# A change to a kernel

A Trainium2 kernel in raw Bass. Each change is traced through the code before it is run; then its result is given, and at the end why.

## The inputs

From the reference program:

~~~python
D_MODEL = 1024
BATCH = 1
SEQ = 1024
DEPTH = 1
CHUNK = 64
Q_BLOCK = 128
HEAD_DIM = 64
A_HEADS = 4
A_VDIM = 2 * HEAD_DIM
B_HEADS = 8
B_LEFT_CHUNKS = 8
B_BAND = (B_LEFT_CHUNKS + 1) * CHUNK
B_REL_CLIP = 128
C_HEADS = 8
T5_BUCKETS = 32
T5_MAX_DIST = 2048
N_BRANCH = 3
A_QK_W = A_HEADS * 2 * HEAD_DIM
A_V_W = A_HEADS * A_VDIM
B_W = B_HEADS * HEAD_DIM
C_W = C_HEADS * HEAD_DIM
IN_WIDTH = 2 * A_QK_W + A_V_W + 3 * B_W + 3 * C_W + C_HEADS + N_BRANCH * D_MODEL
D_FF = -(-8 * D_MODEL // (3 * 256)) * 256
RMS_EPS = 1e-6
NEG_INF = -1e30
kernel_name = "hybrid_gated_diff_band_forget_block"
_drawn_inputs = setup_inputs
def setup_inputs(seed: int = 0) -> dict:
    key = jax.random.key(seed)
    ks = jax.random.split(key, 20)
    f32 = jnp.float32
    nrm = lambda k, shape, s: jax.random.normal(k, shape, f32) * s
    return {
        "x": nrm(ks[0], (BATCH, SEQ, D_MODEL), 1.0),
        "norm_mix_g": 1.0 + nrm(ks[1], (DEPTH, D_MODEL), 0.05),
        "w_in": nrm(ks[2], (DEPTH, D_MODEL, IN_WIDTH), D_MODEL ** -0.5),
        "b_forget": jax.random.uniform(ks[3], (DEPTH, C_HEADS), f32, 2.0, 6.0),
        "diff_lambda": nrm(ks[4], (DEPTH, 4, HEAD_DIM), 0.1),
        "diff_subln_g": 1.0 + nrm(ks[5], (DEPTH, A_VDIM), 0.05),
        "t5_table": nrm(ks[6], (T5_BUCKETS, A_HEADS), 0.5),
        "b_rel_table": nrm(ks[7], (DEPTH, B_REL_CLIP + CHUNK, B_HEADS), 0.5),
        "w_br_a": nrm(ks[8], (DEPTH, A_V_W, D_MODEL), A_V_W ** -0.5),
        "w_br_b": nrm(ks[9], (DEPTH, B_W, D_MODEL), B_W ** -0.5),
        "w_br_c": nrm(ks[10], (DEPTH, C_W, D_MODEL), C_W ** -0.5),
        "w_out": nrm(ks[11], (DEPTH, D_MODEL, D_MODEL), D_MODEL ** -0.5),
        "norm_ffn_g": 1.0 + nrm(ks[12], (DEPTH, D_MODEL), 0.05),
        "w_gate_up": nrm(ks[13], (DEPTH, D_MODEL, 2 * D_FF), D_MODEL ** -0.5),
        "w_down": nrm(ks[14], (DEPTH, D_FF, D_MODEL), D_FF ** -0.5),
        "final_norm_g": 1.0 + nrm(ks[15], (D_MODEL,), 0.05),
    }
def setup_inputs(seed=0):
    import zlib
    import numpy as np
    out = dict(_drawn_inputs(seed))
    spreads = {}
    factors = {'diff_lambda': 50.801}
    for name, (base, spread) in spreads.items():
        noise = np.random.default_rng([zlib.crc32(name.encode()), seed]).standard_normal(out[name].shape)
        drawn = base * np.exp(spread * noise) if base else spread * noise
        out[name] = __import__('jax').numpy.asarray(drawn.astype(out[name].dtype))
    for name, factor in factors.items():
        out[name] = (out[name] * factor).astype(out[name].dtype)
    return out
~~~

## The kernel

This version passes the check below. Parts that the changes do not touch are left out, as marked.

~~~python
import math
from contextlib import ExitStack
import numpy as np
import concourse.bass as bass
from concourse import mybir
F32 = mybir.dt.float32
F32R = mybir.dt.float32r
ALU = mybir.AluOpType
ACT = mybir.ActivationFunctionType
AX = mybir.AxisListType
P = 128
D = 1024
T = 1024
KT = D // P
TT = T // P
HALF = 512
CHUNK = 64
HD = 64
A_HEADS, B_HEADS, C_HEADS = 4, 8, 8
BR_W = 512
# ... lines 21 to 37 left out
A_SPAN = T
B_SPAN = BAND_TILES * P
A_VEC = A_SPAN + P - 1
B_VEC = B_SPAN + P - 1
# ... lines 42 to 57 left out
PIECE_K = 2
GROUP_PIECES = KT // PIECE_K
# ... lines 60 to 78 left out
    unit = UPB * b + du + 2 * it
# ... lines 80 to 82 left out
    return dict(unit=unit, local=local, step=STEPS * unit, chunks=chunks, turns=turns,
                banks=chunks + V_CHUNKS * unit)
def build(nc, x, norm_mix_g, w_in, b_forget, diff_lambda, diff_subln_g, t5_table, b_rel_table,
          w_br_a, w_br_b, w_br_c, w_out, norm_ffn_g, w_gate_up, w_down, final_norm_g,
          t5_onehot, rel_onehot, out):
    scratch = dict(
        bias_a=nc.dram_tensor("bias_a_scratch", (A_HEADS, P, A_VEC), F32, kind="Internal").ap(),
        bias_b=nc.dram_tensor("bias_b_scratch", (B_HEADS, P, B_VEC), F32, kind="Internal").ap(),
        neg_c=nc.dram_tensor("neg_c_scratch", (C_HEADS, T), F32, kind="Internal").ap(),
# ... lines 92 to 94 left out
    w_in_k = w_in[0].rearrange("(k p) n -> p k n", p=P)
    with ExitStack() as whole:
        sb = lambda name, shape, dt=F32: whole.enter_context(nc.sbuf_tensor(name, shape, dt))
        keep = dict(
            h_hi=sb("h_hi", [P, KT, T], F32R), h_lo=sb("h_lo", [P, KT, T], F32R),
            ident=sb("ident", [P, P]), ident_r=sb("ident_r", [P, P], F32R),
            causal_r=sb("causal_r", [P, P], F32R),
            c_col=sb("c_col", [P, TT * C_HEADS]), neg_lam=sb("neg_lam", [P, 1]),
            gain_mix=sb("gain_mix", [P, KT]), gain_sub=sb("gain_sub", [P, 1]),
            gain_ffn=sb("gain_ffn", [P, KT]),
            w_raw=sb("w_raw", [P, 2, KT, P]),
            w_hi=sb("w_hi", [P, 2, KT, P], F32R), w_lo=sb("w_lo", [P, 2, KT, P], F32R),
        )
        ps = whole.enter_context(nc.psum_tensor("ps", [P, 8 * HALF], F32))
# ... lines 109 to 111 left out
        with ExitStack() as late:
            merged = late.enter_context(nc.sbuf_tensor("merged", [P, KT * T], F32))
            keep["act_hi"] = late.enter_context(nc.sbuf_tensor("act_hi", [P, BR_K, T], F32R))
            keep["act_lo"] = late.enter_context(nc.sbuf_tensor("act_lo", [P, BR_K, T], F32R))
            block_merge(nc, ps, keep, scratch, merged, w_in_k, (w_br_a, w_br_b, w_br_c), w_out)
            block_ffn(nc, ps, keep, merged, x_tiles, w_out, w_gate_up, w_down, final_norm_g, out)
def bank(ps, n, width=HALF, rows=P):
    return ps[0:rows, n * HALF:n * HALF + width]
def three_passes(nc, out, w_hi, w_lo, x_hi, x_lo, first, last):
    nc.tensor.matmul(out, w_hi, x_hi, start=first, stop=False)
    nc.tensor.matmul(out, w_hi, x_lo, start=False, stop=False)
    return nc.tensor.matmul(out, w_lo, x_hi, start=False, stop=last)
def block_norm(nc, ps, keep, scratch, x_tiles, norm_mix_g, w_in_k, b_forget, diff_lambda, diff_subln_g,
               t5_table, b_rel_table, norm_ffn_g, t5_onehot, rel_onehot):
    h_hi, h_lo, ident = keep["h_hi"], keep["h_lo"], keep["ident"]
    with ExitStack() as ctx:
        sb = lambda name, shape, dt=F32: ctx.enter_context(nc.sbuf_tensor(name, shape, dt))
        sem = lambda name: ctx.enter_context(nc.semaphore(name))
        x_all = sb("x_all", [P, TT, D])
        junk = sb("square_out", [P, 2, D])
        ssq, mean, root, inv, tmp = (sb(n, [P, TT]) for n in ("ssq", "mean", "root", "inv", "newton"))
        rstd = sb("rstd", [P, TT])
        wf, wf_hi, wf_lo = sb("wf", [P, KT, 8]), sb("wf_hi", [P, KT, 8], F32R), sb("wf_lo", [P, KT, 8], F32R)
        bf = sb("bf", [C_HEADS, 1])
        lam_in, lam_prod, lam_dot = sb("lam_in", [P, 4 * HD]), sb("lam_prod", [P, 2, HD]), sb("lam_dot", [P, 2])
        lam_exp = sb("lam_exp", [P, 2])
        mask = sb("mask", [P, P])
        t5, t5_hot, t5_vec = sb("t5", [T5_BUCKETS, A_HEADS]), sb("t5_hot", [T5_BUCKETS, A_VEC]), sb("t5_vec", [A_HEADS, A_VEC])
        rel = sb("rel", [P, 2, B_HEADS])
        rel_hot, rel_vec = sb("rel_hot", [P, 2, B_VEC]), sb("rel_vec", [B_HEADS, B_VEC])
# ... lines 142 to 147 stand in the diff
        scaled, turned, h_hi_done, h_lo_done = sem("x_scaled"), sem("x_turned"), sem("h_hi_done"), sem("h_lo_done")
        made, consts = sem("pool_made"), sem("consts_done")
        vec_ready, vec_out, bias_stored = sem("bias_vec_ready"), sem("bias_vec_out"), sem("bias_stored")
        wf_split, wf_high = sem("wf_split"), sem("wf_high")
        logit, z_done, na_done, ex_done, lg_done, lf_done, cum_done = (sem(n) for n in
# ... lines 153 to 159 left out
        def _(sp):
            sp.dma_start(t5[:, :], t5_table).then_inc(tables_loaded, 16)
            sp.dma_start(t5_hot[:, :], t5_onehot).then_inc(tables_loaded, 16)
            sp.dma_start(rel[:, 0, :], b_rel_table[0][0:P, :]).then_inc(tables_loaded, 16)
            sp.dma_start(rel[0:REL_ROWS - P, 1, :], b_rel_table[0][P:REL_ROWS, :]).then_inc(tables_loaded, 16)
            sp.dma_start(rel_hot[:, 0, :], rel_onehot[0:P, :]).then_inc(tables_loaded, 16)
# ... lines 166 to 171 stand in the diff
            sp.wait_ge(neg_done, 1)
            sp.dma_start(scratch["neg_c"], ncum[:, :]).then_inc(c_stored, 16)
            sp.wait_ge(c_stored, 16)
            sp.wait_ge(bias_stored, 32)
        @block.gpsimd
        def _(pool):
            nc.gpsimd.memset(ident[:, :], 0.0).then_inc(made, 1)
            nc.gpsimd.memset(mask[:, :], 0.0).then_inc(made, 1)
            nc.gpsimd.memset(ones[:, :], 1.0).then_inc(made, 1)
            pool.wait_ge(made, 3)
            nc.gpsimd.affine_select(out=ident[:, :], in_=ident[:, :], compare_op=ALU.not_equal, fill=1.0,
# ... lines 183 to 188 stand in the diff
                act.dma_start(keep["gain_mix"][:, :], norm_mix_g[0].rearrange("(k p) -> p k", p=P)).then_inc(small_loaded, 16)
                act.dma_start(keep["gain_ffn"][:, :], norm_ffn_g[0].rearrange("(k p) -> p k", p=P)).then_inc(small_loaded, 16)
                act.dma_start(keep["gain_sub"][:, :], diff_subln_g[0].rearrange("(p a) -> p a", a=1)).then_inc(small_loaded, 16)
                act.dma_start(wf[:, :, :], w_in_k[:, :, FORGET_COL:FORGET_COL + C_HEADS]).then_inc(small_loaded, 16)
                act.dma_start(bf[:, :], b_forget[0].rearrange("(p a) -> p a", a=1)).then_inc(small_loaded, 16)
# ... lines 194 to 213 stand in the diff
                act.wait_ge(logit, half + 1)
                nc.scalar.activation(z[:, half * HALF:(half + 1) * HALF], bank(ps, 4 + half, rows=C_HEADS), ACT.Identity,
                                     bias=bf[:, :]).then_inc(z_done, 1)
# ... lines 217 to 221 left out
        def _(dve):
# ... lines 223 to 227 left out
            for n, (lo, hi) in enumerate(a_cuts):
                dve.wait_ge(vec_ready, n + 1)
                nc.vector.tensor_copy(t5_vec[:, lo:hi], bank(ps, n, hi - lo, A_HEADS)).then_inc(vec_out, 1)
            for n, (lo, hi) in enumerate(b_cuts):
                dve.wait_ge(vec_ready, len(a_cuts) + n + 1)
                nc.vector.tensor_copy(rel_vec[:, lo:hi], bank(ps, 4 + n, hi - lo, B_HEADS)).then_inc(vec_out, 1)
            dve.wait_ge(wf_high, 1)
            nc.vector.tensor_tensor(wf_lo[:, :, :], wf[:, :, :], wf_hi[:, :, :].bitcast(F32), ALU.subtract).then_inc(wf_split, 1)
            dve.wait_ge(small_loaded, 96)
            for j in range(2):
                nc.vector.tensor_tensor_reduce(
                    out=lam_prod[:, j, :], in0=lam_in[:, 2 * j * HD:(2 * j + 1) * HD],
                    in1=lam_in[:, (2 * j + 1) * HD:(2 * j + 2) * HD], scale=1.0, scalar=0.0,
                    op0=ALU.mult, op1=ALU.add, accum_out=lam_dot[:, j:j + 1]).then_inc(lam_dots, 1)
            dve.wait_ge(made, 5)
            nc.vector.tensor_copy(keep["ident_r"][:, :], ident[:, :]).then_inc(consts, 1)
            nc.vector.tensor_copy(keep["causal_r"][:, :], mask[:, :]).then_inc(consts, 1)
            link(nc.vector.tensor_scalar(keep["gain_sub"][:, :], keep["gain_sub"][:, :], 1.0 - LAM_INIT, None, ALU.mult))
            for half in range(2):
                c = slice(4 * half, 4 * half + 4)
                dve.wait_ge(squared, 4 * half + 4)
                nc.vector.tensor_scalar(mean[:, c], ssq[:, c], 1.0 / D, EPS, ALU.mult, ALU.add).then_inc(mean_done, 1)
                dve.wait_ge(mean_done, half + 1)
                dve.wait_ge(root_done, half + 1)
# ... lines 252 to 263 stand in the diff
            dve.wait_ge(z_done, 2)
            nc.vector.scalar_tensor_tensor(out=na[:, :], in0=z[:, :], scalar=-1.0, in1=z[:, :], op0=ALU.mult, op1=ALU.min).then_inc(na_done, 1)
            dve.wait_ge(lg_done, 1)
            nc.vector.scalar_tensor_tensor(out=lf[:, :], in0=z[:, :], scalar=0.0, in1=lg[:, :], op0=ALU.min, op1=ALU.subtract).then_inc(lf_done, 1)
            dve.wait_ge(lf_done, 1)
            nc.vector.tensor_tensor_scan(cum[:, :], ones[:, :], lf[:, :], 0.0, ALU.mult, ALU.add).then_inc(cum_done, 1)
            dve.wait_ge(cum_done, 1)
            nc.vector.tensor_scalar(ncum[:, :], cum[:, :], -1.0, None, ALU.mult).then_inc(neg_done, 1)
            dve.wait_ge(c_turned, 1)
            nc.vector.tensor_copy(keep["c_col"][:, :], bank(ps, 6, TT * C_HEADS)).then_inc(c_out, 1)
        @block.tensor
        def _(pe):
            pe.wait_ge(tables_loaded, 96)
            for n, (lo, hi) in enumerate(a_cuts):
                nc.tensor.matmul(bank(ps, n, hi - lo, A_HEADS), t5[:, :], t5_hot[:, lo:hi], start=True, stop=True).then_inc(vec_ready, 1)
            for n, (lo, hi) in enumerate(b_cuts):
                nc.tensor.matmul(bank(ps, 4 + n, hi - lo, B_HEADS), rel[:, 0, :], rel_hot[:, 0, lo:hi], start=True, stop=False)
                nc.tensor.matmul(bank(ps, 4 + n, hi - lo, B_HEADS), rel[0:REL_ROWS - P, 1, :], rel_hot[0:REL_ROWS - P, 1, lo:hi],
# ... lines 282 to 304 stand in the diff
                                           cum[:, i * P:(i + 1) * P], ident[0:C_HEADS, 0:C_HEADS])
            last.then_inc(c_turned, 1)
def newton_rstd(nc, link, rstd, mean, root, inv, tmp):
    link(nc.vector.reciprocal(inv, root))
    link(nc.vector.tensor_tensor(tmp, inv, inv, ALU.mult))
    link(nc.vector.tensor_tensor(tmp, tmp, mean, ALU.mult))
    link(nc.vector.tensor_scalar(tmp, tmp, -0.5, 1.5, ALU.mult, ALU.add))
    link(nc.vector.tensor_tensor(rstd, inv, tmp, ALU.mult))
def block_attention(nc, ps, keep, scratch, w_in_k, w_br_b):
    h_hi, h_lo, ident = keep["h_hi"], keep["h_lo"], keep["ident"]
    with ExitStack() as ctx:
        sb = lambda name, shape, dt=F32: ctx.enter_context(nc.sbuf_tensor(name, shape, dt))
        sem = lambda name: ctx.enter_context(nc.semaphore(name))
        q_st = sb("q_stack", [P, 2, 2, T], F32R)
        k_st = sb("k_stack", [P, 2, 4, T], F32R)
        v_st = sb("v_split", [P, 2, TT, 2 * P], F32R)
        v_fm = sb("v_feature_major", [P, T])
        probs = sb("probs", [P, 4, T])
        bias = sb("bias", [P, 2, 2, T])
        pt_hi, pt_lo = sb("probs_t_hi", [P, 4, HALF], F32R), sb("probs_t_lo", [P, 4, HALF], F32R)
        w_raw, w_hi, w_lo = keep["w_raw"], keep["w_hi"], keep["w_lo"]
        heads = sb("heads_out", [P, 2, TT, P])
# ... lines 327 to 329 left out
        w_loaded = [sem("w_loaded0"), sem("w_loaded1")]
        w_hi_done, w_split = sem("w_hi_done"), sem("w_split")
        proj_ready, proj_hi, proj_out = sem("proj_ready"), sem("proj_hi"), sem("proj_out")
# ... lines 333 to 337 left out
        probs_ready, rinv_ready, ratio_ready, mixed = sem("probs_ready"), sem("rinv_ready"), sem("ratio_ready"), sem("maps_mixed")
        turned, turned_hi, turned_out = sem("chunk_turned"), sem("chunk_hi"), sem("chunk_out")
        pv_chunk, o_low_ready, o_out = sem("pv_chunk"), sem("o_low_ready"), sem("o_out")
# ... lines 341 to 347 stand in the diff
        @block.sync
        def _(sp):
            def load_slab(w):
# ... lines 351 to 358 stand in the diff
                dst = bias[:, unit % 2, :, :]
                if b == 0:
                    src = bass.AP(scratch["bias_a"].tensor, u * P * A_VEC + P - 1, [[A_VEC - 1, P], [0, 2], [1, A_SPAN]])
                elif b == 1:
                    dst = bias[:, unit % 2, :, T - B_SPAN:T]
                    src = bass.AP(scratch["bias_b"].tensor, 2 * u * P * B_VEC + P - 1,
                                  [[B_VEC - 1, P], [P * B_VEC, 2], [1, B_SPAN]])
                else:
                    src = bass.AP(scratch["neg_c"].tensor, 2 * u * T, [[0, P], [T, 2], [1, T]])
                sp.dma_start(dst, src).then_inc(bias_loaded[unit % 2], 16)
            def shift_k(unit):
                sp.wait_ge(proj_out, 6 * unit + 2)
                buf = k_st[:, unit % 2, :, :].bitcast(F32)
                sp.dma_start(buf[HD:P, 0:2, :], buf[0:HD, 0:2, :]).then_inc(k_shifted, 16)
                sp.dma_start(buf[0:HD, 2:4, :], buf[HD:P, 2:4, :]).then_inc(k_shifted, 16)
            def store_heads(unit):
                b, u = divmod(unit, UPB)
                sp.wait_ge(o_out, counts(b, 0, u)["turns"] + UNIT_TURNS[b])
# ... lines 377 to 386 stand in the diff
                if unit >= 1:
                    store_heads(unit - 1)
                if unit >= 2:
                    sp.wait_ge(heads_stored, 16 * (unit - 1))
                    sp.sem_inc(heads_free, 1)
                if unit + 1 < UNITS:
                    load_slab(3 * unit + 4)
                    load_bias(unit + 1)
                    shift_k(unit + 1)
                    load_slab(3 * unit + 5)
                if unit + 2 < UNITS:
                    load_slab(3 * unit + 6)
            sp.wait_ge(w_split, LAST_SLAB)
            sp.dma_start(w_raw[:, 0, :, :], w_in_k[:, :, GATE_COL + D:GATE_COL + D + P]).then_inc(w_loaded[0], 16)
            sp.wait_ge(w_split, LAST_SLAB + 1)
            sp.dma_start(w_raw[:, 1, 0:BR_K, :], w_br_b[0].rearrange("(k p) n -> p k n", p=P)[:, :, 0:P]).then_inc(w_loaded[1], 16)
# ... lines 403 to 405 left out
        def _(pool):
# ... lines 407 to 415 left out
                pool.wait_ge(bias_masked, unit + 1)
            def split_lo(w, end=KT):
                pool.wait_ge(w_hi_done, w + 1)
# ... lines 419 to 426 stand in the diff
            for unit in range(UNITS):
                if unit < UNITS - 1:
                    split_lo(3 * unit + 4)
                    mask(unit + 1)
                    split_lo(3 * unit + 5)
                    if unit < UNITS - 2:
                        split_lo(3 * unit + 6)
            split_lo(LAST_SLAB + 1)
            split_lo(LAST_SLAB + 2, BR_K)
        @block.scalar
        def _(act):
            def split_hi(w, slot, pair):
# ... lines 439 to 454 stand in the diff
                    dst = v_st[:, par, 4 * lc:4 * lc + 4, 0:P]
                    src = turn_bank[lc % 2].rearrange("p (t f) -> p t f", t=4)
                else:
                    dst = v_st[:, par, 4 * lc:4 * lc + 4, :].rearrange("p t (m x f) -> p t m x f", m=2, x=2)[:, :, :, 0, :]
                    src = turn_bank[lc % 2].rearrange("p (t m f) -> p t m f", t=4, m=2)
                nc.scalar.activation(dst, src, ACT.Copy).then_inc(turned_hi, 1)
            def exp(b, c, s):
                i, m = divmod(s, 2)
# ... lines 463 to 467 left out
                nc.scalar.activation(probs[:, s % 4, 0:n], probs[:, s % 4, 0:n], ACT.Exp, scale=-1.0,
                                     bias=(shift if b == 2 else neg_max)[:, s % 4:s % 4 + 1],
                                     accum_out=rowsum[:, s % 4:s % 4 + 1]).then_inc(probs_ready, 1)
            def chunks_hi(b, c, s):
                done = chunks_through(b, s - 1)
                for j, size in enumerate(chunks_of(b, s // 2)):
                    lc = done + j
                    act.wait_ge(turned, c["banks"] + (V_CHUNKS + lc + 1))
                    if lc >= 4:
                        act.wait_ge(pv_chunk, c["chunks"] + (lc - 3))
                    nc.scalar.activation(pt_hi[:, lc % 4, 0:size * P], turn_bank[lc % 2][:, 0:size * P], ACT.Copy).then_inc(turned_hi, 1)
            def o_low_part(b, c, s):
                turn = turns_of(b).index(s)
                width, col = (P, 2 * (s // 2 % 2)) if b == 0 else (HD, s % 4)
                act.wait_ge(pv_chunk, c["chunks"] + chunks_through(b, s))
                act.wait_ge(rinv_ready, c["turns"] + (turn + 1))
                nc.scalar.activation(o_low[:, turn % 2, 0:width], pv_bank[:, width:2 * width], ACT.Copy,
                                     scale=rinv[:, col:col + 1]).then_inc(o_low_ready, 1)
            def unit_body(b, it, du, project=True, split_next=True):
# ... lines 487 to 493 left out
                for s in range(STEPS + 2):
# ... lines 495 to 502 left out
                    if project and s in SPLIT_AT[b] and (SPLIT_AT[b][s] < 3 or split_next):
                        j = SPLIT_AT[b][s]
# ... lines 505 to 512 stand in the diff
            project_out(0, 2, 0)
            project_out(0, 3, 0)
            split_hi(3, 1, 1)
            project_out(0, 4, 0)
            project_out(0, 5, 0)
            for b in range(2):
                with act.Fori(0, UPB // 2) as it:
                    unit_body(b, it, 0)
                    unit_body(b, it, 1)
# ... lines 522 to 524 left out
            act.wait_ge(proj_ready, 6 * UNITS)
            for slot, end in enumerate((KT, BR_K)):
                act.wait_ge(w_loaded[slot], 8 * LAST_SLAB + 24)
                nc.scalar.activation(w_hi[:, slot, 0:end, :], w_raw[:, slot, 0:end, :], ACT.Copy).then_inc(w_hi_done, 1)
            unit_body(2, 1, 1, project=False)
# ... lines 530 to 550 stand in the diff
                dve.wait_ge(turned_hi, c["banks"] + (lc + 1))
                if b == 0:
                    hi, lo = (v_st[:, par, 4 * lc:4 * lc + 4, x * P:(x + 1) * P] for x in range(2))
                    src = turn_bank[lc % 2].rearrange("p (t f) -> p t f", t=4)
                else:
                    both = v_st[:, par, 4 * lc:4 * lc + 4, :].rearrange("p t (m x f) -> p t m x f", m=2, x=2)
                    hi, lo = (both[:, :, :, x, :] for x in range(2))
                    src = turn_bank[lc % 2].rearrange("p (t m f) -> p t m f", t=4, m=2)
                nc.vector.tensor_tensor(lo, src, hi.bitcast(F32), ALU.subtract).then_inc(turned_out, 1)
            def read_scores(b, c, s):
                i, m = divmod(s, 2)
                n = tiles_of(b, i)[1] * P
                col = slice(s % 4, s % 4 + 1)
                dve.wait_ge(scores_ready, c["step"] + (s + 1))
                if s >= 4:
                    dve.wait_ge(turned, c["banks"] + (V_CHUNKS + chunks_through(b, s - 4 if b else s - 3)))
                if b < 2:
                    dve.sem_inc(scores_seen, 1)
                window = bias[:, c["par"], m, 0:n] if b == 2 else bias[:, c["par"], m, T - n:T]
                nc.vector.tensor_tensor_reduce(out=probs[:, s % 4, 0:n], in0=scores[m][:, 0:n], in1=window, scale=-1.0,
                                               scalar=3.0e38, op0=ALU.add, op1=ALU.min,
                                               accum_out=neg_max[:, col]).then_inc(scores_read, 1)
                if b == 2:
                    h = 2 * c["local"] + m
                    c_q = keep["c_col"][:, i * C_HEADS + h:i * C_HEADS + h + 1]
                    dve.wait_ge(scores_read, c["step"] + (s + 1))
                    nc.vector.tensor_scalar(shift[:, col], neg_max[:, col], c_q, c_q, ALU.subtract, ALU.add).then_inc(shift_ready, 1)
            def chunks_low(b, c, s):
                done = chunks_through(b, s - 1)
                for j, size in enumerate(chunks_of(b, s // 2)):
                    lc = done + j
                    dve.wait_ge(turned_hi, c["banks"] + (V_CHUNKS + lc + 1))
                    nc.vector.tensor_tensor(pt_lo[:, lc % 4, 0:size * P], turn_bank[lc % 2][:, 0:size * P],
                                            pt_hi[:, lc % 4, 0:size * P].bitcast(F32), ALU.subtract).then_inc(turned_out, 1)
# ... lines 585 to 587 left out
            def mix_maps(c, i):
# ... lines 589 to 593 left out
                nc.vector.tensor_scalar(ratio[:, i % 2:i % 2 + 1], rowsum[:, q:q + 1], rinv[:, q + 1:q + 2],
                                        keep["neg_lam"][:, :], ALU.mult, ALU.mult).then_inc(ratio_ready, 1)
                dve.wait_ge(ratio_ready, c["turns"] + (i + 1))
                nc.vector.scalar_tensor_tensor(out=probs[:, q, 0:n], in0=probs[:, q + 1, 0:n], scalar=ratio[:, i % 2:i % 2 + 1],
                                               in1=probs[:, q, 0:n], op0=ALU.mult, op1=ALU.add).then_inc(mixed, 1)
            def o_out_part(b, c, s):
# ... lines 600 to 606 left out
                nc.vector.scalar_tensor_tensor(out=heads[:, c["par"], i, at:at + width], in0=pv_bank[:, 0:width],
                                               scalar=rinv[:, col:col + 1], in1=o_low[:, turn % 2, 0:width],
                                               op0=ALU.mult, op1=ALU.add).then_inc(o_out, 1)
# ... lines 610 to 646 left out
        def _(pe):
            def piece(unit, n, slot):
                g, part = divmod(n, GROUP_PIECES)
                j = g // 2
# ... lines 651 to 660 stand in the diff
            def score(b, c, s):
                i, m = divmod(s, 2)
                par = c["par"]
                first, n = tiles_of(b, i)
                if s == 0:
                    pe.wait_ge(proj_out, 6 * c["unit"] + 4)
# ... lines 667 to 669 left out
                q = q_st[:, par, m, i * P:(i + 1) * P]
                for at in range(0, n * P, HALF):
                    w = min(HALF, n * P - at)
                    keys = slice(first * P + at, first * P + at + w)
                    diagonal = b == 2 and at + w == n * P
                    dst = scores[m][:, at:at + w]
                    nc.tensor.matmul(dst, q, k_st[:, par, 2 * m, keys], start=True, stop=False)
                    last = nc.tensor.matmul(dst, q, k_st[:, par, 2 * m + 1, keys], start=False, stop=not diagonal)
# ... lines 678 to 681 left out
            def turn_v(c):
                pe.wait_ge(proj_out, 6 * c["unit"] + 6)
                for lc in range(V_CHUNKS):
                    for j in range(4):
                        last = nc.tensor.transpose(turn_bank[lc % 2][:, j * P:(j + 1) * P],
                                                   v_fm[:, (4 * lc + j) * P:(4 * lc + j + 1) * P], ident[:, :])
                    last.then_inc(turned, 1)
            def turn_probs(b, c, s):
                done = chunks_through(b, s - 1)
                i = s // 2
                if b == 0:
                    pe.wait_ge(mixed, c["turns"] + (i + 1))
                    src = probs[:, 2 * (i % 2), :]
                else:
                    pe.wait_ge(probs_ready, c["step"] + (s + 1))
                    src = probs[:, s % 4, :]
                tile = 0
                for j, size in enumerate(chunks_of(b, i)):
# ... lines 700 to 705 left out
                    last.then_inc(turned, 1)
            def times_v(b, c, s):
# ... lines 708 to 715 left out
                for j, size in enumerate(chunks_of(b, i)):
                    lc = done + j
                    pe.wait_ge(turned_out, c["banks"] + (V_CHUNKS + lc + 1))
                    for x in range(size):
                        v = v_st[:, c["par"], first + tile, at:at + width]
                        nc.tensor.matmul(pv_bank[:, 0:width], pt_hi[:, lc % 4, x * P:(x + 1) * P], v,
                                         start=tile == 0, stop=False)
                        last = nc.tensor.matmul(pv_bank[:, 0:width], pt_lo[:, lc % 4, x * P:(x + 1) * P], v,
# ... lines 724 to 726 left out
            def unit_body(b, it, du, project=True):
# ... lines 728 to 730 left out
                def next_pieces(n):
                    if project:
                        for _ in range(n):
                            slab = done[0] // (2 * GROUP_PIECES)
# ... lines 735 to 741 left out
                for s in range(STEPS + 1):
                    if s + 2 < STEPS:
                        score(b, c, s + 2)
                    if s in turns:
                        turn_probs(b, c, s)
# ... lines 747 to 753 stand in the diff
                    unit_body(b, it, 0)
                    unit_body(b, it, 1)
            unit_body(2, 0, 0)
# ... lines 757 to 759 left out
def block_merge(nc, ps, keep, scratch, merged, w_in_k, w_br, w_out):
    h_hi, h_lo, ident = keep["h_hi"], keep["h_lo"], keep["ident"]
    with ExitStack() as ctx:
        sb = lambda name, shape, dt=F32: ctx.enter_context(nc.sbuf_tensor(name, shape, dt))
        sem = lambda name: ctx.enter_context(nc.semaphore(name))
        o_in = sb("heads_in", [P, TT, BR_W])
        o_hi = [sb("o_hi", [P, BR_K, T], F32R), keep["act_hi"]]
        o_lo = [sb("o_lo", [P, BR_K, T], F32R), keep["act_lo"]]
        g_raw, g_hi, g_lo = (keep[n][:, 0, :, :] for n in ("w_raw", "w_hi", "w_lo"))
        b_raw, b_hi, b_lo = (keep[n][:, 1, 0:BR_K, :] for n in ("w_raw", "w_hi", "w_lo"))
        sig, prod = sb("gate_sigmoid", [P, 2, HALF]), sb("gated", [P, 2, HALF])
        o_tile = sb("heads_tile", [P, BR_W])
        sq = sb("sub_square", [P, TT * P])
        ssq, mean, root, inv, tmp, rstd = (sb("sub_" + n, [P, TT * A_HEADS]) for n in ("ssq", "mean", "root", "inv", "tmp", "rstd"))
        o_loaded = [sem(f"o_loaded{t}") for t in range(TT)]
        g_loaded, g_high, g_split = sem("gate_w_loaded"), sem("gate_w_hi"), sem("gate_w_split")
        b_loaded, b_high, b_split = sem("branch_w_loaded"), sem("branch_w_hi"), sem("branch_w_split")
        squared, ssq_done, mean_done, root_done = sem("sub_squared"), sem("sub_ssq"), sem("sub_mean"), sem("sub_root")
# ... lines 778 to 780 left out
        staged, turned, o_hi_done, o_lo_done = sem("heads_staged"), sem("o_turned"), sem("o_hi_done"), sem("o_lo_done")
        gate_ready, branch_ready = sem("gate_ready"), sem("branch_ready")
        sig_done, gated, summed = sem("sig_done"), sem("gated_done"), sem("merge_summed")
        ORDER = (1, 2, 0)
# ... lines 785 to 798 left out
        def _(sp):
            def load_heads(b, t):
                sp.dma_start(o_in[:, t, :], scratch["heads"][ORDER[b]][t * P:(t + 1) * P, :]).then_inc(o_loaded[t], 16)
            for b in range(N_BRANCH):
                br = w_br[ORDER[b]][0].rearrange("(k p) n -> p k n", p=P)
                def slabs(nt, q):
                    if isinstance(q, int) and q == 0:
                        sp.sem_inc(g_loaded, 16)
                        sp.sem_inc(b_loaded, 16)
                        for t in range(TT):
                            load_heads(0, t)
                    else:
# ... lines 811 to 813 left out
                        sp.dma_start(g_raw, w_in_k[:, :, bass.ds(nt * P + (GATE_COL + ORDER[b] * D), P)]).then_inc(g_loaded, 16)
# ... lines 815 to 818 left out
                    if isinstance(nt, int) and nt == 0 and b + 1 < N_BRANCH:
                        for t in range(TT):
                            if b == 0:
                                sp.wait_ge(turned, t + 1)
# ... lines 823 to 826 left out
            for slot, used in enumerate((g_split, b_split)):
                sp.wait_ge(used, LAST + 1)
                sp.dma_start(keep["w_raw"][:, slot, :, :].rearrange("p k n -> p (k n)"), out_w[slot]).then_inc(out_loaded, 16)
        @block.scalar
        def _(act):
            def gate_hi(q):
# ... lines 833 to 835 left out
                nc.scalar.activation(g_hi, g_raw, ACT.Copy).then_inc(g_high, 1)
            def o_high(b, t):
                act.wait_ge(turned, t + (TURNS * b + 1))
                nc.scalar.activation(o_hi[b % 2][:, :, bass.ds(t * P, P)], turn_view(t), ACT.Copy,
                                     scale=keep["gain_sub"][:, :] if ORDER[b] == 0 else 1.0).then_inc(o_hi_done, 1)
# ... lines 841 to 875 left out
        def _(dve):
# ... lines 877 to 884 left out
            def o_low(b, t):
                part = o_lo[b % 2][:, :, bass.ds(t * P, P)]
# ... lines 887 to 891 left out
            def norm_heads():
# ... lines 893 to 895 left out
                for h in range(A_HEADS):
                    part = o_in[:, :, h * P:(h + 1) * P]
# ... lines 898 to 907 left out
            def stage(b, t):
# ... lines 909 to 912 left out
                src = o_in[:, bass.ds(t, 1), :].rearrange("p t f -> p (t f)")
# ... lines 914 to 961 left out
        def _(pe):
            def turn(b, t):
# ... lines 964 to 970 left out
                for k in range(BR_K):
                    src = o_tile if b else o_in[:, t, :]
                    last = nc.tensor.transpose(turn_view(t)[:, k, :], src[:, k * P:(k + 1) * P], ident[:, :])
                last.then_inc(turned, 1)
            def tile_body(b, nt, q):
# ... lines 976 to 978 left out
                for half in range(2):
                    cols = slice(half * HALF, (half + 1) * HALF)
# ... lines 981 to 992 left out
                for half in range(2):
                    cols = slice(half * HALF, (half + 1) * HALF)
# ... lines 995 to 1000 left out
def block_ffn(nc, ps, keep, merged, x_tiles, w_out, w_gate_up, w_down, final_norm_g, out):
    h_hi, h_lo, ident = keep["h_hi"], keep["h_lo"], keep["ident"]
# ... lines 1003 to 1006 left out
    with ExitStack() as ctx:
        sb = lambda name, shape, dt=F32: ctx.enter_context(nc.sbuf_tensor(name, shape, dt))
        sem = lambda name: ctx.enter_context(nc.semaphore(name))
        res = sb("residual", [P, TT, D])
        act_hi, act_lo = keep["act_hi"], keep["act_lo"]
        w_raw, gu_hi, gu_lo = (keep[n].rearrange("p s k n -> p s (k n)") for n in ("w_raw", "w_hi", "w_lo"))
# ... lines 1013 to 1015 left out
        ssq, mean, root, inv, tmp, rstd = (sb("res_" + n, [P, 2 * TT]) for n in ("ssq", "mean", "root", "inv", "tmp", "rstd"))
        normed = merged[:, 0:4 * D].rearrange("p (t d) -> p t d", t=4)
        junk = merged[:, 4 * D:6 * D].rearrange("p (t d) -> p t d", t=2)
        res_loaded = [sem(f"res_loaded{t}") for t in range(TT)]
        gain_loaded = sem("gain_loaded")
        w_loaded = [sem("wf_loaded0"), sem("wf_loaded1")]
        w_hi_done, w_split = sem("wf_hi_done"), sem("wf_split4")
        m_hi, m_lo = sem("merged_hi"), sem("merged_lo")
        down_ready, added = sem("down_ready"), sem("res_added")
        squared, mean_done, root_done, scaled, turned, h2_hi, h2_lo = (sem("res_" + n) for n in
# ... lines 1026 to 1035 left out
        w_hi = {kind: gu_hi[:, kind % 2, :] for kind in (G0, U0, G1, U1)} | {D0: down_hi[:, 0, :], D1: down_hi[:, 1, :]}
        w_lo = {kind: gu_lo[:, kind % 2, :] for kind in (G0, U0, G1, U1)} | {D0: down_lo[:, 0, :], D1: down_lo[:, 1, :]}
# ... lines 1038 to 1043 left out
        def pair_slabs(i, last=False):
# ... lines 1045 to 1058 left out
        def _(sp):
            def load(kind, i, number, slot):
# ... lines 1061 to 1064 left out
                if kind in (D0, D1):
                    src = down_w[:, bass.ds(2 * i + (kind - D0), 1), :].rearrange("p k n -> p (k n)")
                    dst = w_raw[:, slot, :]
                else:
                    col = (0 if kind in (G0, G1) else D_FF) + (P if kind in (G1, U1) else 0)
                    src = gate_w[:, :, bass.ds(2 * P * i + col, P)]
# ... lines 1071 to 1104 left out
        def _(act):
            def split_hi(slab):
                kind, i, number, raw, loads = slab
                act.wait_ge(w_loaded[raw], 16 * loads + 16)
                slot_free(act, kind, i)
                nc.scalar.activation(w_hi[kind], w_raw[:, raw, :], ACT.Copy).then_inc(w_hi_done, 1)
# ... lines 1111 to 1145 left out
            def h_high(half):
                for k in range(KT):
                    g = half * KT + k
                    act.wait_ge(turned, g + 1)
                    nc.scalar.activation(h_hi[:, k, half * HALF:(half + 1) * HALF], turn_bank(g), ACT.Copy,
                                         scale=keep["gain_ffn"][:, k:k + 1]).then_inc(h2_hi, 1)
# ... lines 1152 to 1185 left out
        def _(dve):
# ... lines 1187 to 1191 left out
            def split_lo(slab):
                kind, i, number, raw, _ = slab
                dve.wait_ge(w_hi_done, number + 1)
                nc.vector.tensor_tensor(w_lo[kind], w_raw[:, raw, :], w_hi[kind].bitcast(F32),
                                        ALU.subtract).then_inc(w_split, 1)
            def add_group(group, outputs=range(OUTS)):
                for o in outputs:
                    t, c = divmod(o, 2)
                    cols = slice(c * HALF, (c + 1) * HALF)
# ... lines 1201 to 1406 left out
~~~

## The check

Each version is built for the chip and then run in the instruction-level simulator with its race detector on. The run must end, and the outputs must be finite and agree with the reference within bounds. A version can fail by a data race, a semaphore race, a deadlock, NaN or inf, wrong values, a read of memory that it has not written, or a refusal by the build. The simulator fills memory that was never written with NaN and refuses most reads of bytes that still belong to an earlier tile.

## Change 1, to the kernel above

~~~diff
--- before.py
+++ after.py
@@ -142,6 +142,7 @@
         z, na, ex, lg, lf, ones, cum, ncum = (sb(n, [C_HEADS, T]) for n in
             ("forget_z", "forget_na", "forget_ex", "forget_ln", "forget_log", "ones", "cum", "neg_cum"))
         x_loaded = [sem(f"x_loaded{t}") for t in range(TT)]
+        slab_loaded, slab_high, slab_low = [sem("slab_loaded0"), sem("slab_loaded1")], sem("slab_hi"), sem("slab_lo")
         tables_loaded, small_loaded = sem("tables_loaded"), sem("small_loaded")
         squared, mean_done, root_done, rstd_done = sem("squared"), sem("mean_done"), sem("root_done"), sem("rstd_done")
         chain = sem("dve_chain")
@@ -166,6 +167,8 @@
             sp.dma_start(rel_hot[0:REL_ROWS - P, 1, :], rel_onehot[P:REL_ROWS, :]).then_inc(tables_loaded, 16)
             for t in range(TT):
                 sp.dma_start(x_all[:, t, :], x_tiles[:, t, :]).then_inc(x_loaded[t], 16)
+            for slot, part in enumerate((1, 0)):
+                sp.dma_start(keep["w_raw"][:, slot, :, :], w_in_k[:, :, part * BR_W:part * BR_W + P]).then_inc(slab_loaded[slot], 16)
             sp.wait_ge(vec_out, len(a_cuts) + len(b_cuts))
             sp.dma_start(scratch["bias_a"], t5_vec[:, :].unsqueeze(1).to_broadcast([A_HEADS, P, A_VEC])).then_inc(bias_stored, 16)
             sp.dma_start(scratch["bias_b"], rel_vec[:, :].unsqueeze(1).to_broadcast([B_HEADS, P, B_VEC])).then_inc(bias_stored, 16)
@@ -183,6 +186,12 @@
                                     base=0, pattern=[[-1, P]], channel_multiplier=1).then_inc(made, 1)
             nc.gpsimd.affine_select(out=mask[:, :], in_=mask[:, :], compare_op=ALU.is_ge, fill=NEG,
                                     base=0, pattern=[[-1, P]], channel_multiplier=1).then_inc(made, 1)
+            pool.wait_ge(made, 5)
+            for slot in range(2):
+                pool.wait_ge(slab_high, slot + 1)
+                nc.gpsimd.tensor_tensor(keep["w_lo"][:, slot, :, :], keep["w_raw"][:, slot, :, :],
+                                        keep["w_hi"][:, slot, :, :].bitcast(F32), ALU.subtract).then_inc(slab_low, 1)
+                pool.wait_ge(slab_low, slot + 1)
         @block.scalar
         def _(act):
             with nc.allow_non_contiguous_dma(reason="a few hundred short runs, once"):
@@ -194,20 +203,23 @@
             act.dma_start(lam_in[:, :], diff_lambda[0].rearrange("(o a) d -> o (a d)", o=1).to_broadcast([P, 4 * HD])).then_inc(small_loaded, 16)
             act.wait_ge(small_loaded, 96)
             nc.scalar.activation(wf_hi[:, :, :], wf[:, :, :], ACT.Copy).then_inc(wf_high, 1)
-            for t in range(TT):
-                act.wait_ge(x_loaded[t], 16)
-                if t >= 2:
-                    act.wait_ge(squared, t - 1)
-                nc.scalar.activation(junk[:, t % 2, :], x_all[:, t, :], ACT.Square,
-                                     accum_out=ssq[:, t:t + 1]).then_inc(squared, 1)
             for half in range(2):
+                for t in range(4 * half, 4 * half + 4):
+                    act.wait_ge(x_loaded[t], 16)
+                    if t >= 2:
+                        act.wait_ge(squared, t - 1)
+                    nc.scalar.activation(junk[:, t % 2, :], x_all[:, t, :], ACT.Square,
+                                         accum_out=ssq[:, t:t + 1]).then_inc(squared, 1)
                 act.wait_ge(mean_done, half + 1)
                 nc.scalar.activation(root[:, 4 * half:4 * half + 4], mean[:, 4 * half:4 * half + 4], ACT.Sqrt).then_inc(root_done, 1)
-                for k in range(KT):
-                    g = half * KT + k
-                    act.wait_ge(turned, g + 1)
-                    nc.scalar.activation(h_hi[:, k, half * HALF:(half + 1) * HALF], bank(ps, g % 4), ACT.Copy,
-                                         scale=keep["gain_mix"][:, k:k + 1]).then_inc(h_hi_done, 1)
+            for g in range(2 * KT):
+                half, k = divmod(g, KT)
+                act.wait_ge(turned, g + 1)
+                nc.scalar.activation(h_hi[:, k, half * HALF:(half + 1) * HALF], bank(ps, g % 4), ACT.Copy,
+                                     scale=keep["gain_mix"][:, k:k + 1]).then_inc(h_hi_done, 1)
+            for slot in range(2):
+                act.wait_ge(slab_loaded[slot], 16)
+                nc.scalar.activation(keep["w_hi"][:, slot, :, :], keep["w_raw"][:, slot, :, :], ACT.Copy).then_inc(slab_high, 1)
             act.wait_ge(lam_dots, 2)
             nc.scalar.activation(lam_exp[:, :], lam_dot[:, :], ACT.Exp).then_inc(lam_exps, 1)
             for half in range(2):
@@ -252,12 +264,12 @@
                 newton_rstd(nc, link, rstd[:, c], mean[:, c], root[:, c], inv[:, c], tmp[:, c])
                 for t in range(4 * half, 4 * half + 4):
                     nc.vector.tensor_scalar(x_all[:, t, :], x_all[:, t, :], rstd[:, t:t + 1], None, ALU.mult).then_inc(scaled, 1)
-                for k in range(KT):
-                    g = half * KT + k
-                    dve.wait_ge(h_hi_done, g + 1)
-                    part = (slice(None), k, slice(half * HALF, (half + 1) * HALF))
-                    nc.vector.scalar_tensor_tensor(out=h_lo[part], in0=bank(ps, g % 4), scalar=keep["gain_mix"][:, k:k + 1],
-                                                   in1=h_hi[part].bitcast(F32), op0=ALU.mult, op1=ALU.subtract).then_inc(h_lo_done, 1)
+            for g in range(2 * KT):
+                half, k = divmod(g, KT)
+                dve.wait_ge(h_hi_done, g + 1)
+                part = (slice(None), k, slice(half * HALF, (half + 1) * HALF))
+                nc.vector.scalar_tensor_tensor(out=h_lo[part], in0=bank(ps, g % 4), scalar=keep["gain_mix"][:, k:k + 1],
+                                               in1=h_hi[part].bitcast(F32), op0=ALU.mult, op1=ALU.subtract).then_inc(h_lo_done, 1)
             dve.wait_ge(lam_exps, 1)
             link(nc.vector.tensor_tensor(lam_dot[:, 0:1], lam_exp[:, 0:1], lam_exp[:, 1:2], ALU.subtract))
             link(nc.vector.tensor_scalar(keep["neg_lam"][:, :], lam_dot[:, 0:1], LAM_INIT, -1.0, ALU.add, ALU.mult))
@@ -282,23 +294,29 @@
                                  start=False, stop=True).then_inc(vec_ready, 1)
             pe.wait_ge(made, 5)
             pe.wait_ge(vec_out, len(a_cuts) + len(b_cuts))
-            for g in range(2 * KT):
-                half, k = divmod(g, KT)
-                pe.wait_ge(scaled, 4 * half + 4)
-                if g >= 4:
-                    pe.wait_ge(h_lo_done, g - 3)
-                for j in range(4):
-                    last = nc.tensor.transpose(bank(ps, g % 4)[:, j * P:(j + 1) * P],
-                                               x_all[:, 4 * half + j, k * P:(k + 1) * P], ident[:, :])
-                last.then_inc(turned, 1)
-            pe.wait_ge(wf_split, 1)
-            pe.wait_ge(h_lo_done, 2 * KT)
+            for half in range(2):
+                for k in range(KT):
+                    g = half * KT + k
+                    pe.wait_ge(scaled, 4 * half + 4)
+                    if g >= 4:
+                        pe.wait_ge(h_lo_done, g - 3)
+                    for j in range(4):
+                        last = nc.tensor.transpose(bank(ps, g % 4)[:, j * P:(j + 1) * P],
+                                                   x_all[:, 4 * half + j, k * P:(k + 1) * P], ident[:, :])
+                    last.then_inc(turned, 1)
+                pe.wait_ge(wf_split, 1)
+                cols = slice(half * HALF, (half + 1) * HALF)
+                for k in range(KT):
+                    pe.wait_ge(h_lo_done, half * KT + k + 1)
+                    last = three_passes(nc, bank(ps, 4 + half, rows=C_HEADS), wf_hi[:, k, :], wf_lo[:, k, :],
+                                        h_hi[:, k, cols], h_lo[:, k, cols], k == 0, k == KT - 1)
+                last.then_inc(logit, 1)
+            pe.wait_ge(slab_low, 1)
             for half in range(2):
                 cols = slice(half * HALF, (half + 1) * HALF)
                 for k in range(KT):
-                    last = three_passes(nc, bank(ps, 4 + half, rows=C_HEADS), wf_hi[:, k, :], wf_lo[:, k, :],
-                                        h_hi[:, k, cols], h_lo[:, k, cols], k == 0, k == KT - 1)
-                last.then_inc(logit, 1)
+                    three_passes(nc, bank(ps, half), keep["w_hi"][:, 0, k, :], keep["w_lo"][:, 0, k, :],
+                                 h_hi[:, k, cols], h_lo[:, k, cols], k == 0, k == KT - 1)
             pe.wait_ge(cum_done, 1)
             for i in range(TT):
                 last = nc.tensor.transpose(ps[:, 6 * HALF + i * C_HEADS:6 * HALF + (i + 1) * C_HEADS],
@@ -341,7 +359,9 @@
         heads_stored, heads_free = sem("heads_stored"), sem("heads_free")
         scores = [ps[:, m * 2 * HALF:(m + 1) * 2 * HALF] for m in range(2)]
         turn_bank = [bank(ps, 4), bank(ps, 5)]
-        proj_bank, pv_bank = bank(ps, 6), bank(ps, 7)
+        pv_bank = bank(ps, 7)
+        def proj_bank(unit, g):
+            return bank(ps, (0, 1, 2, 3, 5, 6)[g] if isinstance(unit, int) and unit == 0 else 6)
         PART = [1, 0, 2]
         LAST_SLAB = 3 * UNITS - 1
         block = ctx.enter_context(nc.Block())
@@ -351,8 +371,7 @@
                 unit, j = divmod(w, 3)
                 b, u = divmod(unit, UPB)
                 col = b * BR_COLS + PART[j] * BR_W + u * P
-                if w >= 2:
-                    sp.wait_ge(w_split, w - 1)
+                sp.wait_ge(w_split, w - 1)
                 sp.dma_start(w_raw[:, w % 2, :, :], w_in_k[:, :, col:col + P]).then_inc(w_loaded[w % 2], 16)
             def load_bias(unit):
                 b, u = divmod(unit, UPB)
@@ -377,10 +396,10 @@
                 sp.dma_start(scratch["heads"][b].rearrange("(t p) f -> p t f", p=P)[:, :, u * P:(u + 1) * P],
                              heads[:, unit % 2, :, :]).then_inc(heads_stored, 16)
             sp.sem_inc(heads_free, 2)
-            load_slab(0)
-            load_slab(1)
+            sp.sem_inc(w_loaded[0], 16)
+            sp.sem_inc(w_loaded[1], 16)
+            load_slab(2)
             load_bias(0)
-            load_slab(2)
             shift_k(0)
             load_slab(3)
             for unit in range(UNITS):
@@ -419,8 +438,7 @@
                 part = (slice(None), w % 2, slice(0, end))
                 nc.gpsimd.tensor_tensor(w_lo[part], w_raw[part], w_hi[part].bitcast(F32), ALU.subtract).then_inc(w_split, 1)
                 pool.wait_ge(w_split, w + 1)
-            split_lo(0)
-            split_lo(1)
+            pool.sem_inc(w_split, 2)
             mask(0)
             split_lo(2)
             split_lo(3)
@@ -439,16 +457,16 @@
                 act.wait_ge(w_loaded[slot], 16 * pair + 16)
                 nc.scalar.activation(w_hi[:, slot, :, :], w_raw[:, slot, :, :], ACT.Copy).then_inc(w_hi_done, 1)
             def project_out(unit, g, par):
-                cols = slice((g % 2) * HALF, (g % 2 + 1) * HALF)
+                cols, src = slice((g % 2) * HALF, (g % 2 + 1) * HALF), proj_bank(unit, g)
                 act.wait_ge(proj_ready, 6 * unit + (g + 1))
                 if g >= 4:
-                    nc.scalar.activation(v_fm[:, cols], proj_bank, ACT.Copy).then_inc(proj_out, 1)
+                    nc.scalar.activation(v_fm[:, cols], src, ACT.Copy).then_inc(proj_out, 1)
                 elif g < 2:
-                    nc.scalar.activation(k_st[0:HD, par, 0, cols], proj_bank[0:HD, :], ACT.Copy).then_inc(proj_hi, 1)
-                    nc.scalar.activation(k_st[HD:P, par, 2, cols], proj_bank[HD:P, :], ACT.Copy).then_inc(proj_hi, 1)
+                    nc.scalar.activation(k_st[0:HD, par, 0, cols], src[0:HD, :], ACT.Copy).then_inc(proj_hi, 1)
+                    nc.scalar.activation(k_st[HD:P, par, 2, cols], src[HD:P, :], ACT.Copy).then_inc(proj_hi, 1)
                 else:
-                    nc.scalar.activation(q_st[0:HD, par, 0, cols], proj_bank[0:HD, :], ACT.Copy, scale=HD ** -0.5).then_inc(proj_hi, 1)
-                    nc.scalar.activation(q_st[HD:P, par, 1, cols], proj_bank[HD:P, :], ACT.Copy, scale=HD ** -0.5).then_inc(proj_hi, 1)
+                    nc.scalar.activation(q_st[0:HD, par, 0, cols], src[0:HD, :], ACT.Copy, scale=HD ** -0.5).then_inc(proj_hi, 1)
+                    nc.scalar.activation(q_st[HD:P, par, 1, cols], src[HD:P, :], ACT.Copy, scale=HD ** -0.5).then_inc(proj_hi, 1)
             def v_hi(b, c, lc, par):
                 act.wait_ge(turned, c["banks"] + (lc + 1))
                 if b == 0:
@@ -505,8 +523,7 @@
                         odd = 3 * (du + 1) + j
                         act.wait_ge(proj_ready, 2 * (slab + (j - 1)))
                         split_hi(slab + j, odd % 2, 6 * b + 3 * it + odd // 2)
-            split_hi(0, 0, 0)
-            split_hi(1, 1, 0)
+            act.sem_inc(w_hi_done, 2)
             project_out(0, 0, 0)
             project_out(0, 1, 0)
             split_hi(2, 0, 1)
@@ -530,21 +547,21 @@
         @block.vector
         def _(dve):
             def project_low(unit, g, par):
-                cols = slice((g % 2) * HALF, (g % 2 + 1) * HALF)
+                cols, src = slice((g % 2) * HALF, (g % 2 + 1) * HALF), proj_bank(unit, g)
                 if g >= 4:
                     return
                 dve.wait_ge(proj_hi, 8 * unit + (2 * g + 1))
                 if g < 2:
-                    nc.vector.tensor_tensor(k_st[0:HD, par, 1, cols], proj_bank[0:HD, :],
+                    nc.vector.tensor_tensor(k_st[0:HD, par, 1, cols], src[0:HD, :],
                                             k_st[0:HD, par, 0, cols].bitcast(F32), ALU.subtract)
                     dve.wait_ge(proj_hi, 8 * unit + (2 * g + 2))
-                    nc.vector.tensor_tensor(k_st[HD:P, par, 3, cols], proj_bank[HD:P, :],
+                    nc.vector.tensor_tensor(k_st[HD:P, par, 3, cols], src[HD:P, :],
                                             k_st[HD:P, par, 2, cols].bitcast(F32), ALU.subtract).then_inc(proj_out, 1)
                 else:
-                    nc.vector.scalar_tensor_tensor(out=q_st[HD:P, par, 0, cols], in0=proj_bank[0:HD, :], scalar=HD ** -0.5,
+                    nc.vector.scalar_tensor_tensor(out=q_st[HD:P, par, 0, cols], in0=src[0:HD, :], scalar=HD ** -0.5,
                                                    in1=q_st[0:HD, par, 0, cols].bitcast(F32), op0=ALU.mult, op1=ALU.subtract)
                     dve.wait_ge(proj_hi, 8 * unit + (2 * g + 2))
-                    nc.vector.scalar_tensor_tensor(out=q_st[0:HD, par, 1, cols], in0=proj_bank[HD:P, :], scalar=HD ** -0.5,
+                    nc.vector.scalar_tensor_tensor(out=q_st[0:HD, par, 1, cols], in0=src[HD:P, :], scalar=HD ** -0.5,
                                                    in1=q_st[HD:P, par, 1, cols].bitcast(F32), op0=ALU.mult,
                                                    op1=ALU.subtract).then_inc(proj_out, 1)
             def v_low(b, c, lc, par):
@@ -651,10 +668,10 @@
                 cols = slice((g % 2) * HALF, (g % 2 + 1) * HALF)
                 if part == 0 and g % 2 == 0:
                     pe.wait_ge(w_split, 3 * unit + (j + 1))
-                if part == 0 and not (isinstance(unit, int) and 6 * unit + g == 0):
+                if part == 0 and not (isinstance(unit, int) and unit == 0):
                     pe.wait_ge(proj_out, 6 * unit + g)
                 for k in range(PIECE_K * part, PIECE_K * (part + 1)):
-                    last = three_passes(nc, proj_bank, w_hi[:, slot, k, :], w_lo[:, slot, k, :],
+                    last = three_passes(nc, proj_bank(unit, g), w_hi[:, slot, k, :], w_lo[:, slot, k, :],
                                         h_hi[:, k, cols], h_lo[:, k, cols], k == 0, k == KT - 1)
                 if part == GROUP_PIECES - 1:
                     last.then_inc(proj_ready, 1)
@@ -747,7 +764,8 @@
                     next_pieces(PIECES_AT[b][s])
                     if s - 1 in turns:
                         times_v(b, c, s - 1)
-            for n in range(6 * GROUP_PIECES):
+            pe.sem_inc(proj_ready, 2)
+            for n in range(2 * GROUP_PIECES, 6 * GROUP_PIECES):
                 piece(0, n, (n // (2 * GROUP_PIECES)) % 2)
             for b in range(2):
                 with pe.Fori(0, UPB // 2) as it:
~~~

### Trace

1. The diff in order.
 - `block_norm` semaphores: adds `slab_loaded` (2), `slab_high`, `slab_low`.
 - SP: two DMAs into `w_raw` slots 0 and 1, columns 512 and 0.
 - Pool: writes `w_lo` slots 0 and 1 after `slab_high`.
 - ACT: squares interleaved by half, all `h_hi` copies after both roots, then `w_hi` slots 0 and 1.
 - DVE: `h_lo` loop moved after both scaling halves.
 - PE: logits for each half follow that half's turns; a new projection goes into banks 0 and 1.
 - Attention: `proj_bank(unit, g)` gives banks 0,1,2,3,5,6 for unit 0.
 - SP, Pool, ACT and PE credit `w_loaded`, `w_split`, `w_hi_done` and `proj_ready` with `sem_inc`.
 - PE: `piece` skips its `proj_out` waits for the whole of unit 0.

2. Slab contents. `load_slab(0)` used PART[0]=1, column 512, slot 0; `load_slab(1)` used PART[1]=0, column 0, slot 1. The new loop `enumerate((1, 0))` gives the same columns and slots. Each `slab_loaded[slot]` has one DMA of 16, and ACT waits for 16. ACT writes `w_hi`, Pool waits `slab_high` slot+1 and writes `w_lo`, and PE waits `slab_low` 1 for slot 0. That order covers raw, high and low of slot 0. Slot 1's low part is held by Pool's own `wait_ge(slab_low, 2)` before Pool leaves the block. GpSimd touches SBUF only, so the operands are legal.

3. Can the reordered norm deadlock? Half 0: ACT squares t=0..3, `squared` becomes 4, DVE gives `mean_done` 1, ACT gives `root_done` 1. DVE scales t=0..3, then waits `squared` 8. ACT proceeds to t=4..7 without waiting on PE, so 8 arrives. In-place scaling of tile 3 follows `squared` 4, and of tile 7 follows 8. PE turns g=0..3 after `scaled` 4; g=4 waits `h_lo_done` 1. DVE reaches g=0 after half 1 scaling, and ACT reaches it after its second root. No cycle forms. Junk slot t%2 is reused at t=2 after `squared` 1 and at t=7 after `squared` 6.

4. Logits. For k=0 in half 0 PE waits `h_lo_done` 1, for k=7 it waits 8, and in half 1 for k=7 it waits 16. `h_lo_done` n follows `h_hi_done` n, so both factors exist. `wf_split` comes from DVE well before. Bank 4 and bank 5 were drained by `vec_out` before this. Each half has its own bank, so `start` at k=0 clears no other open sum.

5. New projection in block 1. Banks 0 and 1 last held g=12 and g=13. The wait for `h_lo_done` 16 stands before it, so both readers of those banks are done. ACT afterwards reads banks 4 and 5 and DVE reads bank 6; neither meets 0 or 1. The projection has no increment, but the later transposes carry `c_turned`, and the Trainium skill's PSUM page says matmuls start and complete in program order. DVE's final copy waits `c_turned`, so the result is complete before DVE leaves the block.

6. Credits. `w_loaded[0]` goes to 16 by SP, then slab 2 adds 16, and `split_hi(2, 0, 1)` waits 32. `w_loaded[1]` is alike for slab 3. `w_hi_done` is 2, then 3 by slab 2, and Pool's `split_lo(2)` waits 3. `w_split` is 2; `load_slab(2)` needs 1 and `load_slab(3)` needs 2. `split_hi(2)` overwrites `w_hi` slot 0 after `project_out(0, 1, 0)`, that is `proj_ready` 2; slot 0's products ended in the previous block. `split_hi(3)` follows `proj_ready` 4. These counts agree.

7. PE pieces. They run n=8..23, so g = 2..5; `part` runs 0..3. g=2 waits `w_split` 2, g=4 waits `w_split` 3. Banks 2,3,5,6 are distinct and free of partial sums. Reads of bank g by ACT follow `proj_ready` g+1, and DVE follows `proj_hi`. With separate banks the removed waits are not needed for bank reuse.

8. Did the removed waits order anything else? `proj_out` has two incrementing engines: DVE for g=0..3 (`project_low`) and ACT for g=4,5 (`v_fm` copies). Formerly g=4's first piece waited `proj_out` 4, so `proj_ready` 5, and with it ACT's first increment, followed all four DVE increments. Now `piece` skips that for unit 0. ACT's `project_out(0, 4, 0)` waits only `proj_ready` 5.

9. Is another path from DVE to ACT present? ACT between g=3 and g=4 runs `split_hi(3, 1, 1)`, which waits `w_loaded[1]` 32. That DMA is issued by SP after `shift_k(0)`, which waits `proj_out` 2. So DVE's g=0 and g=1 precede ACT's increments, and the wait for 2 in `shift_k(0)` stays unambiguous. For g=2 and g=3 no such chain appears: `proj_hi` goes from ACT to DVE only, `w_split` 3 depends on ACT and Pool, and `project_out` never waits on DVE.

10. Consequence at the reader. `score` with s=0 has `pe.wait_ge(proj_out, 6 * c["unit"] + 4)`, which is 4 for unit 0. The count 4 can be DVE g=0,1,2,3, or DVE g=0,1 plus ACT g=4,5. In the second case `q_st[HD:P, 0, 0, :]` and `q_st[0:HD, 0, 1, :]` may not be written by DVE. Scores for m=1 also write bank 2, which DVE would still be reading. The wait is met by different increments with nothing ordering them.

11. Could `turn_v`, with its wait for 6, stand before the first `score`? The lines of PE's `unit_body` that call them first are left out. If it stood first, 6 would include all increments and the later 4 would be harmless. The printed lines do not show that; `score` carrying its own smaller wait suggests it comes before the V part is needed.

12. Later units. Unit 1 has g=0 waiting `proj_out` 6, all of unit 0's increments, and its g=4 waits 10, so the old order holds there.

13. Weighing. Norm reordering, slab prefetch and credits close. The remaining fault is `proj_out` 4 for unit 0, reached by DVE and ACT increments in either order. Data races on `q_st` and bank 2 would be its consequence, so a semaphore race is forecast to be reported first. The uncertainty is the left-out call order.

Verdict before the run: it fails with a semaphore race (chance of passing: 27 in 100).

### Result

The version failed with a semaphore race.

~~~text
SemaphoreRace: PE (I-14308) waits for semaphore $149 proj_out >= 4, which can be met by DVE (I-2870) (incremented it to 1), DVE (I-2874) (incremented it to 2), DVE (I-2878) (incremented it to 3), DVE (I-2882) (incremented it to 4) and also by DVE (I-2870) (incremented it to 1), DVE (I-2874) (incremented it to 2), DVE (I-2878) (incremented it to 3), Activation (I-859) (incremented it to 5): on hardware the wait may pass after either.
~~~

## Trying a fix

Steps 8 to 10 found it: PE's `proj_out >= 4` counts either four DVE increments, the fourth being I-2882, or three plus Activation I-859. ACT's first `v_fm` increment must follow DVE's fourth; a wait directly before `project_out(0, 4, 0)` supplies that and keeps PE's removed waits removed.

~~~diff
--- before.py
+++ after.py
@@ -531,4 +531,5 @@
             project_out(0, 3, 0)
             split_hi(3, 1, 1)
+            act.wait_ge(proj_out, 4)
             project_out(0, 4, 0)
             project_out(0, 5, 0)
~~~

Both ACT increments of unit 0 now follow a wait that only DVE's four can meet, so the counts 2, 4 and 6 each have one meaning. DVE needs only `proj_hi` 8, which ACT has already supplied, so a cycle is unlikely; the left-out DVE order was compatible with the same dependency before the change. The remaining risk is a fault the first stop hid, in the credits or the banks. Chance of passing: 86 in 100.

The patched version passed the check.

The run confirms that one wait before Activation's first `v_fm` copy of unit 0 closes the reported race, and the check finds no second fault behind it; the patched version was not run on a chip. It cures the fault. It gives up the overlap of that copy with DVE's g=3 subtraction, while PE's pieces stay free. Restoring only PE's wait for 4 before g=4 would also give the order, but was not tried.

## Why change 1 failed

The rule is in the message: one wait must not be met by different sets of increments. Before the change `pe.wait_ge(proj_out, 6 * unit + g)` stood at 4 before g=4, so `proj_ready` 5, and Activation's first increment behind it, followed all of DVE's.

A chip could be harmed: the Trainium skill's architecture page says engines run in parallel, ordered only by semaphores. If DVE is late, `score` may read unfinished `q_st`. If DVE is still at g=2 when both Activation increments have landed, the first m=1 score may also write bank 2 while DVE reads it, a collision by the PSUM page. Not run; it needs a late DVE.

The trace in hindsight. The forecast of the trace was right. Steps 8 to 10 decided it: the dropped wait at 4, the two engines behind `proj_out`, and the reader in `score`. Step 10's example, DVE g=0,1 plus Activation g=4,5, is another mix the code allows beside the one reported. Step 9 rightly places two DVE increments first, through `shift_k(0)`. Step 11 rested on left-out lines of PE's `unit_body`; the message settles that doubt, since it reports the wait for 4 as ambiguous.

To carry over. When separate banks make a wait unnecessary for buffer reuse, check whether it also kept two engines' increments of one semaphore in order. For each remaining wait on that semaphore, list which sets of increments can reach its value.
